# A change to a kernel

A Trainium2 kernel in raw Bass. Each change is traced through the code before it is run; then its result is given, and at the end why.

## The inputs

From the reference program:

~~~python
D_MODEL = 1024
BATCH = 1
SEQ = 256
DEPTH = 1
NORM_EPS = 1e-5
GLA_HEADS = 4
GLA_DK = 128
GLA_DV = 256
GLA_GATE_RANK = 16
GLA_TAU = 16.0
GLA_CHUNK = 64
SWA_Q_HEADS = 16
SWA_KV_HEADS = 2
SWA_GROUP = SWA_Q_HEADS // SWA_KV_HEADS
SWA_HEAD_DIM = 64
SWA_WINDOW = 128
ROPE_THETA = 10000.0
N_EXPERTS = 32
TOP_K = 4
D_FF = D_MODEL
SWIGLU_LIMIT = 7.0
SWIGLU_ALPHA = 1.702
MOE_BLOCK = 256
SPLIT_SIZES = (
    GLA_HEADS * GLA_DK,
    GLA_HEADS * GLA_DK,
    GLA_HEADS * GLA_DV,
    GLA_HEADS * GLA_DV,
    GLA_GATE_RANK,
    SWA_Q_HEADS * SWA_HEAD_DIM,
    SWA_KV_HEADS * SWA_HEAD_DIM,
    SWA_KV_HEADS * SWA_HEAD_DIM,
    D_MODEL,
    D_MODEL,
)
D_IN = sum(SPLIT_SIZES)
kernel_name = "hybrid_gla_swa_sink_moe"
_drawn_inputs = setup_inputs
def setup_inputs(seed: int = 0) -> dict:
    key = jax.random.key(seed)
    ks = jax.random.split(key, 20)
    f32 = jnp.float32
    L = DEPTH
    def nrm(k, shape, scale):
        return jax.random.normal(k, shape, f32) * scale
    return {
        "x": nrm(ks[0], (BATCH, SEQ, D_MODEL), 1.0),
        "g_mix": 1.0 + nrm(ks[1], (L, D_MODEL), 0.02),
        "w_in": nrm(ks[2], (L, D_MODEL, D_IN), D_MODEL ** -0.5),
        "b_in": nrm(ks[3], (L, D_IN), 0.02),
        "w_gla_gate": nrm(ks[4], (L, GLA_GATE_RANK, GLA_HEADS * GLA_DK), GLA_GATE_RANK ** -0.5),
        "b_gla_gate": nrm(ks[5], (L, GLA_HEADS * GLA_DK), 0.5),
        "g_gla_head": 1.0 + nrm(ks[6], (L, GLA_DV), 0.02),
        "w_gla_out": nrm(ks[7], (L, GLA_HEADS * GLA_DV, D_MODEL), (GLA_HEADS * GLA_DV) ** -0.5),
        "sinks": nrm(ks[8], (L, SWA_Q_HEADS), 1.0),
        "w_swa_out": nrm(ks[9], (L, SWA_Q_HEADS * SWA_HEAD_DIM, D_MODEL), (SWA_Q_HEADS * SWA_HEAD_DIM) ** -0.5),
        "w_out": nrm(ks[10], (L, D_MODEL, D_MODEL), D_MODEL ** -0.5),
        "g_ffn": 1.0 + nrm(ks[11], (L, D_MODEL), 0.02),
        "w_router": nrm(ks[12], (L, D_MODEL, N_EXPERTS), D_MODEL ** -0.5),
        "b_router": nrm(ks[13], (L, N_EXPERTS), 0.01),
        "w_e1": nrm(ks[14], (L, N_EXPERTS, D_MODEL, 2 * D_FF), D_MODEL ** -0.5),
        "b_e1": nrm(ks[15], (L, N_EXPERTS, 2 * D_FF), 0.01),
        "w_e2": nrm(ks[16], (L, N_EXPERTS, D_FF, D_MODEL), D_FF ** -0.5),
        "b_e2": nrm(ks[17], (L, N_EXPERTS, D_MODEL), 0.01),
        "g_final": 1.0 + nrm(ks[18], (D_MODEL,), 0.02),
    }
def setup_inputs(seed=0):
    import zlib
    import numpy as np
    out = dict(_drawn_inputs(seed))
    spreads = {}
    factors = {'g_gla_head': 3.36, 'sinks': 3.502, 'b_e1': 8.0, 'b_e2': 8.0, 'g_final': 2.907}
    for name, (base, spread) in spreads.items():
        noise = np.random.default_rng([zlib.crc32(name.encode()), seed]).standard_normal(out[name].shape)
        drawn = base * np.exp(spread * noise) if base else spread * noise
        out[name] = __import__('jax').numpy.asarray(drawn.astype(out[name].dtype))
    for name, factor in factors.items():
        out[name] = (out[name] * factor).astype(out[name].dtype)
    return out
~~~

## The kernel

This version passes the check below. Parts that the changes do not touch are left out, as marked.

~~~python
from contextlib import ExitStack
import numpy as np
import concourse.bass as bass
from concourse import mybir
ALU = mybir.AluOpType
ACT = mybir.ActivationFunctionType
F32 = mybir.dt.float32
F32R = mybir.dt.float32r
BF16 = mybir.dt.bfloat16
U32 = mybir.dt.uint32
I32 = mybir.dt.int32
AX_X = mybir.AxisListType.X
P = 128
D = 1024
SEQ = 256
TT = SEQ // P
KT = D // P
EPS = 1e-5
# ... lines 19 to 30 left out
NE = 32
TOPK = 4
SLOTS = 64
PASSES = SEQ // SLOTS
LIMIT = 7.0
ALPHA = 1.702
FT = D // P
BW = 512
NSLOT = 16
SLOTW = 2048
# ... lines 41 to 44 left out
CHW = 2 * SLOTW
NCHUNK = NSLOT // 2
CH1, CH2 = 4, 2
CH = CH1 + CH2
UNROLL = 4
BY_HALF = 4
AH = BW // 2
F_ORDER = [0, 1, 4, 5, 2, 3, 6, 7]
PLACE = [6, 7, 4, 5, 0, 1, 2, 3, 8, 9, 10, 11]
HELD = len(PLACE)
# ... lines 55 to 71 left out
C_GMIX, C_BQ, C_BK, C_BGA, C_BGB, C_BGATE, C_GFFN, C_BLR = 0, 8, 12, 16, 24, 32, 36, 44
C_EPS = 45
# ... lines 74 to 84 left out
T_THR = T_IOTA + SLOTS
T_HOT = T_THR + PASSES
# ... lines 87 to 106 left out
def program(nc, x, wblk, wskv, wgate, cv, rows, brow, tab, wrout, be1, be2, gfin, wexp, out):
    with ExitStack() as ctx:
# ... lines 109 to 125 left out
        GR = EXT1[:, 0:SLOTW].rearrange("p (i d) -> p i d", i=TT)
        X = EXT1[:, SLOTW:CHW].rearrange("p (i d) -> p i d", i=TT)
        SQ = EXT2[:, 0:SLOTW].rearrange("p (i d) -> p i d", i=TT)
        SQR = EXT2[:, SLOTW:CHW].rearrange("p (i d) -> p i d", i=TT)
        MX = sb("MX", [P, 4 * D])
# ... lines 131 to 140 left out
        BRW = sb("BRW", [P, 2, BW])
# ... lines 142 to 144 left out
        BE1 = sb("BE1", [3 * NE, 2 * D], BF16)
# ... lines 146 to 157 left out
        def col(c, n=1, p=P):
            return CV[0:p, c:c + n]
        def small(a, n):
            return SM[:, a:a + n]
        S_SS, S_VAR, S_SD, S_RS = small(0, 2), small(2, 2), small(4, 2), small(6, 2)
        S_MX = [small(10 + 4 * b, 4) for b in range(2)]
        S_NM = [small(18 + 4 * b, 4) for b in range(2)]
        S_SUM = [small(26 + 4 * b, 4) for b in range(2)]
# ... lines 166 to 169 left out
        S_GS, S_GVAR, S_GSD, S_GRS = (TAB[:, T_COS + 8 * n:T_COS + 8 * n + 8] for n in range(4))
# ... lines 171 to 180 left out
        S_SQ, S_PRE = small(66, 4), small(70, 1)
        DEAD = TAB[:, T_ONE:T_IOTA]
        IDX = [DEAD[:, 608 + 8 * i:616 + 8 * i].bitcast(U32) for i in range(TT)]
        NBI = DEAD[:, 624:625].bitcast(I32)
# ... lines 185 to 199 left out
        AT = DEAD[:, 0:BW]
        OH = AT[:, 0:TT * TOPK * NE].rearrange("p (i k e) -> p i k e", i=TT, k=TOPK)
        OG = OH
        LGP = AT[:, 0:SEQ]
        LG = AT[:, 256:256 + TT * NE].rearrange("p (i e) -> p i e", i=TT)
        BIG = AT[:, 320:320 + TT * NE].rearrange("p (i e) -> p i e", i=TT)
        MK = AT[:, 384:384 + TT * NE // 2].bitcast(BF16).rearrange("p (i e) -> p i e", i=TT)
        SGM = [AT[:, h * AH:(h + 1) * AH] for h in range(2)]
        SELG = AT[:, AH:2 * AH].rearrange("p (i r c) -> p i r c", i=TT, r=2)
        SEL = DEAD[:, BW:BW + SLOTS].bitcast(BF16).rearrange("p (i c) -> p i c", i=TT)
        SELE = DEAD[0:3 * NE, BW + SLOTS:BW + SLOTS + SLOTS // 2].bitcast(BF16)
        END0, END1 = (ring[:, PLACE[c] * CHW:(PLACE[c] + 1) * CHW] for c in range(2))
        GF = END0[:, 0:D]
        XG = END0[:, D:3 * D].rearrange("p (i d) -> p i d", i=TT)
        OUTB = END1[:, 0:2 * D].rearrange("p (i d) -> p i d", i=TT)
        BE1R = HTf[0:NE, :]
        BE2R = HTf[NE:2 * NE, 0:D].rearrange("p (g w) -> p g w", g=2)
        BE2 = BRW[0:3 * NE, :, SEQ:2 * SEQ].bitcast(BF16)
        SELT = BRW[:, 0, 0:SEQ]
        GLU = BRW[:, 1, 0:AH]
        LIN = ROW[:, R_HEAD:R_HEAD + AH]
        XP = [MX[:, n * D:(n + 1) * D].bitcast(BF16).rearrange("p (i d) -> p i d", i=TT) for n in range(3)]
        XTf, Y = MX[:, 3 * D:3 * D + BW], MX[:, 3 * D + BW:4 * D]
        XT = XTf.rearrange("p (k c) -> p k c", k=KT)
        REST = [XTf, Y]
        KVf = KVRAW.rearrange("p i d -> p (i d)")
        KDf = KD.rearrange("p i d -> p (i d)")
# ... lines 227 to 232 stand in the diff
        be_in, gfin_in = sem("be_in"), sem("gfin_in")
        unit_in = [sem(f"unit_in{q}") for q in range(len(W_SLOTS))]
        hi_ready = sem("hi_ready")
        lo_v, lo_p = sem("lo_v"), sem("lo_p")
        first_used = sem("first_used")
        bias_in = [sem(f"bias_in{q}") for q in range(2)]
# ... lines 239 to 256 left out
        rsf, xg_ready, out_a = sem("rsf"), sem("xg_ready"), sem("out_a")
# ... lines 258 to 267 left out
        c3_in, c4_in = sem("c3_in"), sem("c4_in")
        half_used = sem("half_used")
        resid_done, cnt_read = sem("resid_done"), sem("cnt_read")
        chunk_used = sem("chunk_used")
        sel_ready, xg_full, xt_ready = sem("sel_ready"), sem("xg_full"), sem("xt_ready")
        u_read, glu_ready, sgm_ready, act_ready = sem("u_read"), sem("glu_ready"), sem("sgm_ready"), sem("act_ready")
        y_ready, at_full, at_ready = sem("y_ready"), sem("at_full"), [sem(f"at_ready{h}") for h in range(2)]
        selg_ready, selT_full, selT_a, selT_b = sem("selg_ready"), sem("selT_full"), sem("selT_a"), sem("selT_b")
        sele_ready, be1_ready = sem("sele_ready"), sem("be1_ready")
        xp1, rest1, xp2, xp3 = sem("xp1"), sem("rest1"), sem("xp2"), sem("xp3")
        moe_done, xf_ready, ssqf, varf, sdf, out_ready, out_done = (
            sem("moe_done"), sem("xf_ready"), sem("ssqf"), sem("varf"), sem("sdf"), sem("out_ready"), sem("out_done"))
# ... lines 280 to 319 left out
        def _(sp):
            for i in range(TT):
                sp.dma_start(X[:, i, :], x[i * P:(i + 1) * P, :]).then_inc((x_in, x_in1)[i], 16)
            def bias(n):
# ... lines 324 to 341 left out
            for u in range(NU):
# ... lines 343 to 352 left out
                if u == 6:
                    sp.dma_start(WG[0:RANK, :], wgate).then_inc(row_in, 16)
                    sp.dma_start(ROW[:], rows.partition_broadcast(P)).then_inc(row_in, 16)
# ... lines 356 to 372 left out
            def load(c, turn=0):
                s, dst = slot_of(c)
                n = turn * (UNROLL * CH) + c
                sp.wait_ge(chunk_used, n - HELD + 1)
                if n >= NE * CH - 3:
# ... lines 378 to 380 left out
                    sp.dma_start(dst[:, half:CHW], chunk_in(n)[:, half:CHW]).then_inc(rest_in, 16)
# ... lines 382 to 385 left out
                elif c % (UNROLL * CH) == UNROLL * CH - 2:
                    sp.sem_inc(c4_in, 16)
                if c % CH == CH - 1:
                    sp.sem_inc(half_in, 16)
            def load_pair(turn, p0, c):
                even, odd, dst = pair_of(c)
                sp.wait_ge(chunk_used, turn * (UNROLL * CH) + c + 1 - HELD + 1)
# ... lines 393 to 396 left out
                elif c == UNROLL * CH - 2:
                    sp.sem_inc(c4_in, 16)
                if c % CH == CH - 2:
                    sp.sem_inc(half_in, 16)
            def load_body(turn, p0):
                for c in range(0, UNROLL * CH, 2):
# ... lines 403 to 411 left out
            def refill_by_half(n):
                s, dst = slot_of(n + HELD)
                src = chunk_in(n + HELD)
                half = CHW // 2
                sp.wait_ge(half_used, n + 1)
                sp.dma_start(dst[:, 0:half], src[:, 0:half]).then_inc(slot_in[s], 16)
                sp.wait_ge(chunk_used, n + 1)
                sp.dma_start(dst[:, half:CHW], src[:, half:CHW]).then_inc(slot_in[s], 16)
            for n in range(BY_HALF):
                refill_by_half(n)
            for n in range(HELD + BY_HALF, 2 * UNROLL * CH - HELD):
                load(n)
            for c in range(HELD, 2 * HELD, 2):
                load_pair(1, UNROLL * CH // 2, c)
# ... lines 426 to 434 stand in the diff
            with sp.If(passes > 1):
                sp.wait_ge(c3_in, 16 * (NE // UNROLL))
                sp.wait_ge(c4_in, 16 * (NE // UNROLL))
                sp.wait_ge(half_in, 16 * NE)
# ... lines 439 to 445 stand in the diff
                sp.dma_start(out[i * P:(i + 1) * P, BW:D], OUTB[:, i, BW:D]).then_inc(out_done, 16)
                if i == 0:
                    sp.wait_ge(out_a, 1)
                    sp.dma_start(out[0:P, 0:BW], OUTB[:, 0, 0:BW]).then_inc(out_done, 16)
            sp.wait_ge(out_done, 2 * 16 * TT)
        @block.gpsimd
        def _(pool):
# ... lines 453 to 457 left out
            def gr_finish(u):
                n, m = (u - 14) // 2, u % 2
                part = GR[:, m, n * BW:(n + 1) * BW]
                pool.wait_ge(gr_sig, u - 13)
                nc.gpsimd.tensor_tensor(part, part, SIG[:, m * BW:(m + 1) * BW], ALU.mult).then_inc(gr_half, 1)
                pool.wait_ge(gr_half, u - 13)
                pv = part.rearrange("p (h d) -> p h d", h=2)
# ... lines 465 to 485 left out
        def _(pe):
            mm = nc.tensor.matmul
# ... lines 488 to 654 left out
            def gla_scores():
# ... lines 656 to 658 left out
                for h in range(GH):
                    w0, w1, w2 = (w[:, h * SEQ:(h + 1) * SEQ] for w in (W0, W1, W2))
# ... lines 661 to 704 left out
            def part_logits(n):
                for g in range(4):
                    k = 4 * n + g
                    pe.wait_ge(xnT_ready, k // 2 + 1)
                    last = mm(PS[g * NE:(g + 1) * NE, 4, 0:SEQ], WR[:, k, :], xnT[:, k, :], start=(n == 0), stop=(n == 1),
                              skip_group_check=True)
# ... lines 711 to 736 left out
            mm(PS[:, 4, 2 * NE:3 * NE], ones, MK[:, 1, :], start=False, stop=True).then_inc(rank_full, 1)
# ... lines 738 to 743 left out
            def gather():
                for k in range(KT):
                    for n in range(3 * TT):
                        last = mm(PS[:, 7, k * SLOTS:(k + 1) * SLOTS], XP[n // TT][:, n % TT, k * P:(k + 1) * P],
                                  SEL[:, n % TT, :], start=(n == 0), stop=(n == 3 * TT - 1))
                last.then_inc(xg_full, 1)
            def scatter(i):
                for n in range(2):
                    rows = slice(n * SLOTS, (n + 1) * SLOTS)
                    last = mm(bk(2 * i + n), SELT[rows, i * P:(i + 1) * P], Y[rows, :],
                              start=False, stop=True, skip_group_check=True)
                return last
            def both_halves(b, lhsT, rhs, start, stop):
                for g in range(2):
                    last = mm(PS[g * SLOTS:(g + 1) * SLOTS, b, :], lhsT, rhs[:, g * 512:(g + 1) * 512],
                              start=start, stop=stop)
                return last
# ... lines 761 to 764 left out
            gather()
            pe.wait_ge(be1_ready, 1)
            pe.wait_ge(be2_ready, 1)
            pe.wait_ge(cnt_read, 1)
            pe.wait_ge(xs_ready, 1)
            def activation_t(h):
# ... lines 771 to 781 stand in the diff
            def chunk(turn, n):
                s, data = slot_of(n)
                per_turn = UNROLL * CH // HELD
                halves = 1 if s in HALVED and not (turn is FIRST and n < HELD) else 0
                pe.wait_ge(slot_in[s], 16 * (turn * per_turn + n // HELD + 1 + halves))
                return data
            def final_chunk(turns, n):
                s, data = slot_of(n)
                per_turn = UNROLL * CH // HELD
# ... lines 791 to 793 left out
            def first_product(w, c, halfway=None, early=False):
                for kk in range(4):
# ... lines 796 to 798 left out
                    last = both_halves(4 + c // 2, XT[:, k, :], w[:, kk * D:(kk + 1) * D], False, k == KT - 1)
                    if early and kk == 1:
                        last.then_inc(half_used, 1)
                return last
            def expert_start(turn, j):
                e = turn * UNROLL + j
                pe.wait_ge(sele_ready, e + 1)
                pe.wait_ge(selT_a, e + 1)
# ... lines 807 to 825 stand in the diff
                pe.wait_ge(selg_ready, e + 1)
                for i in range(TT):
                    last = nc.tensor.transpose(PS[:, 4, AH + i * P:AH + (i + 1) * P], SELG[:, i], ident)
                last.then_inc(selT_full, 1)
            def expert_end(done, weights, successor=True, halves=None, early=False):
                if successor:
                    pe.wait_ge(sel_ready, done + 1)
                    gather()
                w = weights(3)
# ... lines 835 to 859 stand in the diff
                    if j < UNROLL - 1:
                        expert_end(turn * UNROLL + j + 1, lambda c: chunk(turn, j * CH + c), early=turn is FIRST and j == 0)
            def end_of_turn(turns, successor=True):
                expert_end(turns * UNROLL, lambda c: final_chunk(turns, (UNROLL - 1) * CH + c), successor, 16 * turns)
            turn_of(FIRST)
            pe.wait_ge(np_ready, 1)
            passes = pe.value_load(NBI[0:1, 0:1], min_val=1, max_val=PASSES)
            with pe.Fori(1, passes * (NE // UNROLL)) as turn:
# ... lines 868 to 879 stand in the diff
            steps = [0]
            def link(ins):
                steps[0] += 1
                ins.then_inc(act_step, 1)
                act.wait_ge(act_step, steps[0])
            def split(u):
# ... lines 886 to 888 left out
                fn(h_unit(u, True), w_unit(u), ACT.Copy).then_inc(hi_ready, 1)
            act.dma_start(TAB[:, 0:T_SWA], tab[:, 0:T_SWA]).then_inc(ident_in, 16)
            act.dma_start(CV[:], cv).then_inc(cv_in, 16)
            def preload(func):
                fn(S_PRE, TAB[:, T_ID:T_ID + 1], func).then_inc(act_step, 1)
# ... lines 894 to 896 left out
            preload(ACT.Sqrt)
            for i in range(TT):
                act.wait_ge((x_in, x_in1)[i], 16)
                fn(SQ[:, i, :], X[:, i, :], ACT.Square, accum_out=S_SS[:, i:i + 1]).then_inc(ssq0, 1)
            act.wait_ge(var0, 1)
            fn(S_SD, S_VAR, ACT.Sqrt).then_inc(sd0, 1)
            split(0)
            for a in range(4):
                act.wait_ge(ht_raw, 2 * (a + 1))
                fn(HT_R[:, 2 * a:2 * a + 2, :], HTL[:, 2 * a:2 * a + 2, :], ACT.Copy).then_inc(ht_hi, 1)
# ... lines 907 to 912 left out
            fn(LRT[0:RANK, :], PS[0:RANK, 3, 0:SEQ], ACT.Copy).then_inc(lr_ready, 1)
            def feature_major(i, dst, c, func):
                for half in range(2):
                    u = 2 * i + half
                    act.wait_ge(pj_full[u % NPJ], u // NPJ + 1)
                    for f in range(2):
                        n = 2 * half + f
                        last = fn(dst[half][:, f * SEQ:(f + 1) * SEQ], PS[:, u % NPJ, f * SEQ:(f + 1) * SEQ], func,
                                  bias=col(c + n))
                    last.then_inc(pj_free[u % NPJ], 1)
            act.wait_ge(z_full, 1)
            for h in range(GH):
                fn(TMP[:, h * SEQ:(h + 1) * SEQ], PS[:, 6 + h // 2, (h % 2) * SEQ:(h % 2 + 1) * SEQ], ACT.Identity,
                   bias=col(C_BGATE + h)).then_inc(z_ready, 1)
# ... lines 927 to 930 left out
            fn(W1, W1, ACT.Ln, bias=1.0).then_inc(gate_sp, 1)
# ... lines 932 to 934 left out
            for a in range(2):
                act.wait_ge(qt_full, a + 1)
                fn(qT[:, 2 * a:2 * a + 2, :], PS[:, 4 + a, :].rearrange("p (k t) -> p k t", k=2), ACT.Copy).then_inc(qt_cp, 1)
            split(13)
            def swa_exp(n):
# ... lines 940 to 942 left out
                for hh in range(HG):
                    fn(SS[:, q, hh, 0:ns], SS[:, q, hh, 0:ns], ACT.Exp, bias=S_NM[q][:, hh:hh + 1],
                       accum_out=S_SUM[q][:, hh:hh + 1])
                fn(S_ES[q], S_DS[q], ACT.Exp).then_inc(sw_exp, 1)
# ... lines 947 to 951 left out
            def gr_sigmoid(u):
# ... lines 953 to 956 left out
                fn(SIG[:, m * BW:(m + 1) * BW], GR[:, m, n * BW:(n + 1) * BW], ACT.Sigmoid).then_inc(gr_sig, 1)
            def block_decays():
# ... lines 959 to 962 left out
                fn(v0[:, :, P:SEQ], b0[:, :, P:SEQ], ACT.Exp, scale=1.0 / TAU).then_inc(decay_out, 1)
                for n, w in ((2, W1), (3, W2)):
                    act.wait_ge(decay_in, n)
                    fn(w, w, ACT.Exp, scale=1.0 / TAU).then_inc(decay_out, 1)
            def near_decays():
                act.wait_ge(decay_in, 4)
                act.wait_ge(decay_out, 1)
                fn(B, TMP, ACT.Exp, scale=1.0 / TAU).then_inc(decay_out, 1)
                act.wait_ge(decay_out, 4)
                fn(TMP, TMP, ACT.Exp, scale=-1.0 / TAU).then_inc(decay_out, 1)
# ... lines 973 to 984 left out
            def high_t(dst, full, done):
                for a in range(4):
                    act.wait_ge(full, a + 1)
                    fn(dst[:, 2 * a:2 * a + 2, :], PS[:, 4 + a, :].rearrange("p (k t) -> p k t", k=2), ACT.Copy).then_inc(done, 1)
# ... lines 989 to 996 left out
            for h in range(GH):
                act.wait_ge(gla_o, h + 1)
                act.wait_ge(gla_sq, TT * h)
                for i in range(TT):
                    fn(PS[:, 3, i * GDV:(i + 1) * GDV], PS[:, 4 + h, i * GDV:(i + 1) * GDV], ACT.Square,
                       accum_out=S_GS[:, TT * h + i:TT * h + i + 1]).then_inc(gla_sq, 1)
            act.wait_ge(gla_var, 1)
            fn(S_GSD, S_GVAR, ACT.Sqrt).then_inc(gla_sd, 1)
# ... lines 1005 to 1012 left out
            for c in range(2):
                act.wait_ge(mix_ready, c + 1)
                fn(MIX2[0][:, 2 * c:2 * c + 2, :].rearrange("p k t -> p (k t)"), MIX[c], ACT.Copy).then_inc(mix_hi, 1)
            split(NU - 3)
            split(NU - 2)
            for c in range(2, 4):
                act.wait_ge(mix_ready, c + 1)
                fn(MIX2[0][:, 2 * c:2 * c + 2, :].rearrange("p k t -> p (k t)"), MIX[c], ACT.Copy).then_inc(mix_hi, 1)
# ... lines 1021 to 1024 left out
            def square(q):
                evacuated(act, 2 * NB - 4 + q)
                n, i = q // 2, q % 2
                fn(x_part(XP[0], q), x_part(X, q), ACT.Square, accum_out=S_SQ[:, 2 * i + n:2 * i + n + 1]).then_inc(ssq1, 1)
            def high(q):
                fn(x_part(XP[0], q), x_part(X, q), ACT.Copy).then_inc(xp1, 1)
            def middle(q):
                act.wait_ge(rest1, q + 1)
                fn(x_part(XP[1], q), REST[q % 2], ACT.Copy).then_inc(xp2, 1)
# ... lines 1034 to 1040 left out
            fn(S_SD, S_SS, ACT.Sqrt, scale=1.0 / D, bias=col(C_EPS)).then_inc(sd1, 1)
            middle(2 * TT - 1)
            for i in range(TT):
                act.wait_ge(top_ready, i + 1)
                fn(S_EG[i], S_V8[i][:, 0:TOPK], ACT.Exp, bias=S_NV[i], accum_out=S_ES4[i]).then_inc(eg_ready, 1)
            act.wait_ge(np_ready, 1)
            passes = act.value_load(NBI[0:1, 0:1], min_val=1, max_val=PASSES)
            with act.Fori(0, passes) as b:
                with act.Fori(0, NE) as e:
                    done = b * NE + e
                    for h in range(2):
                        part = slice(h * AH, (h + 1) * AH)
                        act.wait_ge(glu_ready, done * 2 + h + 1)
                        fn(SGM[h], GLU, ACT.Sigmoid, scale=ALPHA).then_inc(sgm_ready, 1)
                        act.wait_ge(at_full, done * 2 + h + 1)
                        if h == 0:
                            act.wait_ge(selT_full, done + 1)
                        fn(AT[:, part], bk(4 + h, AH), ACT.Copy).then_inc(at_ready[h], 1)
                        if h == 0:
# ... lines 1060 to 1083 stand in the diff
        def _(dve):
            v = nc.vector
            steps = [0]
            def link(ins):
                steps[0] += 1
                ins.then_inc(dve_step, 1)
                dve.wait_ge(dve_step, steps[0])
            def mean_eps(ssq, var, n, count_sem, count, done):
                dve.wait_ge(count_sem, count)
                v.tensor_scalar(var, ssq, 1.0 / n, EPS, ALU.mult, ALU.add).then_inc(done, 1)
# ... lines 1094 to 1096 left out
            mean_eps(S_SS, S_VAR, D, ssq0, TT, var0)
            dve.wait_ge(sd0, 1)
            link(v.reciprocal(S_RS, S_SD))
            dve.wait_ge(ident_in, 16)
            for i in range(TT):
                v.tensor_scalar(DIAG[:, i * P:(i + 1) * P], ident, S_RS[:, i:i + 1], None, ALU.mult).then_inc(diag_ready, 1)
            dve.wait_ge(cv_in, 16)
            dve.wait_ge(rsr_full, 1)
            link(v.tensor_copy(RSR, PS[:, 3, 0:SEQ]))
            for a in range(4):
                dve.wait_ge(xt_full, a + 1)
                for k in range(2 * a, 2 * a + 2):
                    v.scalar_tensor_tensor(HTL[:, k, :], PS[:, 4 + a, (k % 2) * SEQ:(k % 2 + 1) * SEQ],
                                           col(C_GMIX + k), RSR, ALU.mult, ALU.mult).then_inc(ht_raw, 1)
# ... lines 1111 to 1123 left out
            def bias_part(part, dst, raw, base, done):
                places = [dst[(base + n) % 3 * NE:((base + n) % 3 + 1) * NE] for n in range(3)]
                if part == 2:
                    v.tensor_copy(places[0], raw).then_inc(done, 1)
# ... lines 1128 to 1148 left out
            def rotate(src, dst, n, i, done):
# ... lines 1150 to 1162 left out
                last.then_inc(done, 1)
                dve.wait_ge(done, i + 1)
# ... lines 1165 to 1237 left out
            v.tensor_copy(KTT[:].rearrange("p g t -> p (g t)"), bk(3)).then_inc(kt_ready, 1)
# ... lines 1239 to 1310 left out
            def rest_t(pair, full, done):
                dve.wait_ge(full, 4)
                for a in range(4):
# ... lines 1314 to 1318 left out
                    v.tensor_tensor(pair[1][:, 2 * a:2 * a + 2, :], PS[:, 4 + a, :].rearrange("p (k t) -> p k t", k=2), hi,
                                    ALU.subtract).then_inc(done, 1)
# ... lines 1321 to 1356 left out
            for i in (13, 14):
                for half in range(2):
# ... lines 1359 to 1361 left out
                    v.tensor_tensor(MIX[c], bk(u % NPJ), MIX[c], ALU.mult).then_inc(pj_free[u % NPJ], 1)
# ... lines 1363 to 1375 left out
            for i in (15, 16):
                for half in range(2):
# ... lines 1378 to 1380 left out
                    v.tensor_tensor(GB[c], bk(u % NPJ), GB[c], ALU.mult).then_inc(pj_free[u % NPJ], 1)
                    evacuated(dve, u)
                    v.tensor_tensor(MIX[c], MIX[c], GB[c], ALU.add).then_inc(mix_ready, 1)
# ... lines 1384 to 1392 left out
            v.memset(SELT[0:SLOTS, :], 0.0).then_inc(selT_a, 1)
            v.memset(SELT[SLOTS:P, :], 0.0).then_inc(selT_b, 1)
            gffn = col(C_GFFN, KT)
            for i in (17, 18):
                for m in range(TT):
# ... lines 1398 to 1400 left out
                    v.tensor_tensor(xs, bk(u % NPJ), xs, ALU.add).then_inc(pj_free[u % NPJ], 1)
# ... lines 1402 to 1406 left out
            v.tensor_reduce(S_SS, S_SQ.rearrange("p (i n) -> p i n", i=TT), AX_X, ALU.add).then_inc(var1, 1)
# ... lines 1408 to 1431 left out
            v.tensor_reduce(MK, OH.rearrange("p i k e -> p i e k"), AX_X, ALU.max).then_inc(mask_ready, 1)
            dve.wait_ge(mask_ready, 1)
            v.tensor_scalar(BIG, MK, -1e6, 1e6, ALU.mult, ALU.add)
            link(v.tensor_copy(S_RP[:, :, 1:2], left))
            link(v.tensor_tensor(S_RP[:, :, 2:3], left, S_RP[:, :, 1:2], ALU.subtract))
            dve.wait_ge(rank_full, 1)
            link(v.tensor_tensor(RK[:, :, 0:NE], BIG, PS[:, 4, 0:TT * NE].rearrange("p (i e) -> p i e", i=TT), ALU.add))
            x_bank = PS[:, 7, :].rearrange("p (k c) -> p k c", k=KT)
            def scale_bank(b):
                return PS[:, b, 0:SLOTS].unsqueeze(1).broadcast_to([P, KT, SLOTS])
            iota = TAB[:, T_IOTA:T_IOTA + SLOTS].unsqueeze(1).broadcast_to([P, TT, SLOTS])
            iota2 = TAB[:, T_IOTA:T_IOTA + SLOTS].unsqueeze(1).unsqueeze(1).broadcast_to([P, TT, 2, SLOTS])
            def spread(a):
                return a.broadcast_to([P, a.shape[1], SLOTS])
            def spread2(a):
                return a.unsqueeze(3).broadcast_to([P, TT, 2, SLOTS])
            def hot(a):
                return TAB[0:3 * NE, a].broadcast_to([3 * NE, SLOTS])
# ... lines 1450 to 1452 left out
            v.tensor_copy(SELE, hot(slice(T_HOT, T_HOT + 1))).then_inc(sele_ready, 1)
            v.tensor_reduce(S_CNT, PS[:, 4, 2 * NE:3 * NE], AX_X, ALU.max).then_inc(cnt_read, 1)
            dve.wait_ge(xp3, 2 * TT)
            dve.wait_ge(rsb_full, 1)
            v.tensor_tensor(XT, scale_bank(5), spread(gffn.unsqueeze(2)), ALU.mult).then_inc(xs_ready, 1)
# ... lines 1458 to 1464 stand in the diff
            link(last)
            dve.wait_ge(cnt_read, 1)
            link(v.tensor_scalar(S_CMP, TAB[:, T_THR:T_THR + PASSES], S_CNT, None, ALU.is_lt))
            link(v.tensor_reduce(S_NP, S_CMP, AX_X, ALU.add))
            v.tensor_copy(NBI[:], S_NP).then_inc(np_ready, 1)
            dve.wait_ge(eg_ready, TT)
            for i in range(TT):
                last = v.reciprocal(S_RG[i], S_ES4[i])
            link(last)
            for i in range(TT):
                last = v.tensor_scalar(S_GT[i], S_EG[i], S_RG[i], None, ALU.mult)
            link(last)
            gates = SM[:, 44:44 + 4 * TT].rearrange("p (i k) -> p i k", i=TT)
            link(v.tensor_tensor(OG, OH, gates.unsqueeze(3).broadcast_to(top), ALU.mult))
            link(v.tensor_reduce(GT_, OG.rearrange("p i k e -> p i e k"), AX_X, ALU.add))
            v.memset(LIN, 0.0).then_inc(act_ready, 1)
            dve.wait_ge(np_ready, 1)
            passes = dve.value_load(NBI[0:1, 0:1], min_val=1, max_val=PASSES)
            with dve.Fori(0, passes) as b:
                with dve.Fori(0, NE) as e:
                    done = b * NE + e
# ... lines 1486 to 1492 stand in the diff
                        n = done * 2 + h + 1
                        dve.wait_ge(chunk_used, done * CH + 2 * (h + 1))
                        dve.wait_ge(act_ready, n)
                        v.tensor_scalar(GLU, PS[:, 4 + h, 0:AH], LIMIT, None, ALU.min).then_inc(glu_ready, 1)
                        v.tensor_scalar(LIN, PS[:, 4 + h, AH:BW], -LIMIT, LIMIT, ALU.max, ALU.min).then_inc(u_read, 1)
                        dve.wait_ge(glu_ready, n)
                        dve.wait_ge(u_read, n)
                        v.scalar_tensor_tensor(LIN, LIN, 1.0, GLU, ALU.add, ALU.mult).then_inc(lin_ready, 1)
# ... lines 1501 to 1503 left out
                        if h == 0:
                            dve.wait_ge(selT_full, done + 1)
                            dve.wait_ge(scattered, done + 1)
                            dve.wait_ge(at_ready[0], done + 1)
                            v.tensor_copy(SELT[SLOTS:P, :], PS[SLOTS:P, 4, AH:AH + SEQ]).then_inc(selT_b, 1)
                    dve.wait_ge(xg_full, done + 2)
                    v.tensor_tensor(XT, x_bank, spread(gffn.unsqueeze(2)), ALU.mult).then_inc(xs_ready, 1)
# ... lines 1511 to 1532 stand in the diff
    from concourse.bass_utils import run_bass_kernel_spmd
    f = {k: np.asarray(a) for k, a in inputs.items()}
    x = f["x"].reshape(SEQ, D)
    w_in, b_in = f["w_in"][0], f["b_in"][0]
    at = {}
# ... lines 1538 to 1542 left out
    def units(w):
        return w.reshape(2, KH, P, -1).transpose(0, 2, 1, 3).reshape(2, P, -1)
# ... lines 1545 to 1551 left out
    def feature_columns(a):
        return a.reshape(-1, P).T
# ... lines 1554 to 1556 left out
    for c, a in ((C_GMIX, f["g_mix"][0]), (C_BQ, b_in[at["gq"]:at["gq"] + 512]), (C_BK, b_in[at["gk"]:at["gk"] + 512]),
                 (C_BGA, b_in[at["ga"]:at["ga"] + D]), (C_BGB, b_in[at["gb"]:at["gb"] + D]),
                 (C_BGATE, f["b_gla_gate"][0]), (C_GFFN, f["g_ffn"][0])):
        cv[:, c:c + a.size // P] = feature_columns(a)
    cv[:, C_EPS] = EPS
    brow = np.zeros((len(BIAS_ROWS), BW), np.float32)
    for n, name in enumerate(BIAS_ROWS):
        if name == "skv":
            brow[n, 0:KVW] = b_in[s0:s0 + KVW]
            brow[n, KVW:SKVW] = b_in[lr0:lr0 + RANK]
        else:
            c = at[name[:2]] + int(name[2]) * BW
            brow[n] = b_in[c:c + BW]
# ... lines 1570 to 1576 stand in the diff
        "wskv": units(np.concatenate([w_in[:, s0:s0 + KVW], w_in[:, lr0:lr0 + RANK]], axis=1)),
        "wgate": f["w_gla_gate"][0],
        "cv": cv,
        "rows": rows,
        "brow": brow,
        "tab": tables(),
        "wrout": f["w_router"][0].reshape(KT, P, NE).transpose(1, 0, 2),
        "be1": f["b_e1"][0].reshape(NE, 2, 2, AH, 2).transpose(0, 2, 1, 4, 3).reshape(NE, 2 * D),
        "be2": f["b_e2"][0],
        "gfin": f["g_final"][None, :],
        "wexp": np.concatenate([w1, w2], axis=1).reshape(NE * CH // 2, 2, P, CHW).transpose(0, 2, 1, 3).reshape(-1, P, 2 * CHW),
# ... lines 1588 to 1591 left out
    out = nc.dram_tensor("out", (SEQ, D), F32, kind="ExternalOutput").ap()
    program(nc, *args, out)
    res = run_bass_kernel_spmd(nc, [arrays], core_ids=[0])
    return res.results[0]["out"].reshape(1, SEQ, D)
~~~

## The check

Each version is built for the chip and then run in the instruction-level simulator with its race detector on. The run must end, and the outputs must be finite and agree with the reference within bounds. A version can fail by a data race, a semaphore race, a deadlock, NaN or inf, wrong values, a read of memory that it has not written, or a refusal by the build. The simulator fills memory that was never written with NaN and refuses most reads of bytes that still belong to an earlier tile.

## Change 1, to the kernel above

~~~diff
--- before.py
+++ after.py
@@ -227,6 +227,7 @@
         MIX = [SIG[:, 0:BW], SIG[:, BW:D], KVf, KDf]
         GB = [PTf[:, 0:BW], PTf[:, BW:D], PTf[:, D:D + BW], KTf]
         PS = ctx.enter_context(nc.psum_tensor("PS", [P, 8, 512], F32))
+        Y_BANK = [6, 5]
         def bk(b, w=512, p=P):
             return PS[0:p, b, 0:w]
         x_in, ident_in, tab_in, cv_in, row_in = sem("x_in"), sem("ident_in"), sem("tab_in"), sem("cv_in"), sem("row_in")
@@ -426,9 +427,9 @@
             last = NE // UNROLL - 1
             with sp.Fori(2, last) as i:
                 load_body(i, i * (UNROLL * CH // 2))
-            for c in range(0, UNROLL * CH - CH, 2):
+            for c in range(0, CH, 2):
                 load_pair(last, last * (UNROLL * CH // 2), c)
-            for c in range(UNROLL * CH - CH, UNROLL * CH):
+            for c in range(CH, UNROLL * CH):
                 load(c, last)
             sp.wait_ge(np_ready, 1)
             passes = sp.value_load(NBI[0:1, 0:1], min_val=1, max_val=PASSES)
@@ -439,7 +440,7 @@
                 with sp.Fori(1, passes) as b:
                     with sp.Fori(0, NE // UNROLL) as i:
                         load_body(b * (NE // UNROLL) + i, i * (UNROLL * CH // 2))
-            sp.wait_ge(y_ready, passes * NE)
+            sp.wait_ge(y_ready, passes * (2 * NE))
             sp.dma_start(GF, gfin.partition_broadcast(P)).then_inc(gfin_in, 16)
             for i in range(TT):
                 sp.wait_ge(out_ready, i + 1)
@@ -771,11 +772,24 @@
                 for q in range(2):
                     last = nc.tensor.transpose(PS[:, 4 + h, q * P:(q + 1) * P], LIN[:, q * P:(q + 1) * P], ident)
                 last.then_inc(at_full, 1)
-            def second(w, places):
+            def second(w, c, places):
                 for n in places:
                     f = F_ORDER[n]
                     o = (2 * (f % 4) + f // 4) * SLOTS
-                    last = both_halves(6, AT[:, o:o + SLOTS], w[:, n % 4 * D:(n % 4 + 1) * D], False, n == FT - 1)
+                    for g in range(2):
+                        last = mm(PS[g * SLOTS:(g + 1) * SLOTS, Y_BANK[c], 0:AH], AT[:, o:o + SLOTS],
+                                  w[:, (2 * n + g) * AH:(2 * n + g + 1) * AH], start=False, stop=(n == FT - 1))
+                return last
+            def second_bias(c):
+                for g in range(2):
+                    last = mm(PS[g * SLOTS:(g + 1) * SLOTS, Y_BANK[c], 0:AH], SELE, BE2[:, g, c * AH:(c + 1) * AH],
+                              start=True, stop=False)
+                return last
+            def scatter_part(i, c):
+                for n in range(2):
+                    rows = slice(n * SLOTS, (n + 1) * SLOTS)
+                    last = mm(PS[:, 2 * i + n, c * AH:(c + 1) * AH], SELT[rows, i * P:(i + 1) * P],
+                              Y[rows, c * AH:(c + 1) * AH], start=False, stop=True, skip_group_check=True)
                 return last
             FIRST = 0
             HALVED = [place(n) for n in range(BY_HALF)]
@@ -807,19 +821,17 @@
                 pe.wait_ge(selT_b, e + 1)
                 if not (turn is FIRST and j == 0):
                     pe.wait_ge(xt_ready, e + 1)
-                for h in range(2):
-                    both_halves(4 + h, SELE, BE1[:, h * D:(h + 1) * D], True, False)
+                both_halves(4, SELE, BE1[:, 0:D], True, False)
                 if turn is FIRST and j == 0:
                     pe.wait_ge(xt_ready, 1)
                 early = turn is FIRST and j == 0
                 last = first_product(chunk(turn, j * CH + 0), 0, early=early)
-                pe.wait_ge(y_ready, e + 1)
-                for g in range(2):
-                    last = mm(PS[g * SLOTS:(g + 1) * SLOTS, 6, :], SELE, BE2[:, g, :], start=True, stop=False)
-                last.then_inc(chunk_used, 1)
+                pe.wait_ge(y_ready, 2 * e + 2)
+                second_bias(0).then_inc(chunk_used, 1)
                 scatter(0)
                 first_product(chunk(turn, j * CH + 1), 1, early=early).then_inc(chunk_used, 1)
                 scatter(1).then_inc(scattered, 1)
+                both_halves(5, SELE, BE1[:, D:2 * D], True, False)
                 first_product(chunk(turn, j * CH + 2), 2, early=early).then_inc(chunk_used, 1)
                 pe.wait_ge(act_ready, 2 * e + 2)
                 activation_t(0)
@@ -835,25 +847,32 @@
                 first_product(w, 3, (lambda: pe.wait_ge(c3_in, halves)) if halves is not None else None, early).then_inc(chunk_used, 1)
                 w = weights(CH1)
                 pe.wait_ge(at_ready[0], done)
-                last = second(w, range(2))
+                last = second(w, 0, range(4))
                 if not successor:
                     last.then_inc(rsb_full, 1)
                 pe.wait_ge(act_ready, 2 * done + 1)
                 activation_t(1)
-                if halves is not None:
-                    pe.wait_ge(c4_in, halves)
-                second(w, range(2, 4)).then_inc(chunk_used, 1)
                 if successor:
                     pe.wait_ge(selT_a, done + 1)
                     pe.wait_ge(selT_b, done + 1)
                     gather_scale(4)
+                if halves is not None:
+                    pe.wait_ge(c4_in, halves)
+                pe.wait_ge(at_ready[1], done)
+                second_bias(1)
+                second(w, 0, range(4, FT)).then_inc(chunk_used, 1)
                 w = weights(CH1 + 1)
-                pe.wait_ge(at_ready[1], done)
-                last = second(w, range(4, 6))
+                last = second(w, 1, range(4))
                 if not successor:
                     last.then_inc(xg_full, 1)
+                    pe.wait_ge(selT_a, done + 1)
+                    pe.wait_ge(selT_b, done + 1)
+                    pe.wait_ge(y_ready, 2 * done + 1)
+                    for i in range(TT):
+                        last = scatter_part(i, 0)
+                    last.then_inc(moe_done, 1)
                 pe.wait_ge(half_in, 16 * done)
-                second(w, range(6, FT)).then_inc(chunk_used, 1)
+                second(w, 1, range(4, FT)).then_inc(chunk_used, 1)
             def turn_of(turn):
                 for j in range(UNROLL):
                     expert_start(turn, j)
@@ -868,12 +887,9 @@
                 end_of_turn(turn)
                 turn_of(turn)
             end_of_turn(passes * (NE // UNROLL), successor=False)
-            total = passes * NE
-            pe.wait_ge(y_ready, total + 1)
-            pe.wait_ge(selT_a, total + 1)
-            pe.wait_ge(selT_b, total + 1)
+            pe.wait_ge(y_ready, passes * (2 * NE) + 2)
             for i in range(TT):
-                scatter(i).then_inc(moe_done, 1)
+                scatter_part(i, 1).then_inc(moe_done, 1)
         @block.scalar
         def _(act):
             fn = nc.scalar.activation
@@ -1060,24 +1076,22 @@
                             act.wait_ge(scattered, done + 1)
                             fn(SELT[0:SLOTS, :], PS[0:SLOTS, 4, AH:AH + SEQ], ACT.Copy).then_inc(selT_a, 1)
             preload(ACT.Sqrt)
-            def squares(i):
-                act.wait_ge(moe_done, i + 1)
-                for n in range(2):
-                    fn(OUTB[:, i, n * BW:(n + 1) * BW], bk(2 * i + n), ACT.Square,
-                       accum_out=S_SQ[:, 2 * i + n:2 * i + n + 1]).then_inc(ssqf, 1)
-            def root(i):
-                act.wait_ge(varf, i + 1)
-                fn(S_SD[:, i:i + 1], S_VAR[:, i:i + 1], ACT.Sqrt).then_inc(sdf, 1)
+            def squares(i, c):
+                act.wait_ge(moe_done, 1 + c * (i + 1))
+                fn(OUTB[:, i, c * BW:(c + 1) * BW].rearrange("p (n w) -> p n w", n=2),
+                   PS[:, 2 * i:2 * i + 2, c * AH:(c + 1) * AH], ACT.Square,
+                   accum_out=S_SQ[:, 2 * i + c:2 * i + c + 1]).then_inc(ssqf, 1)
             def first_half(i):
-                act.wait_ge(rsf, i + 1)
-                act.wait_ge(xg_ready, 2 * i + 1)
+                act.wait_ge(rsf, 1)
+                act.wait_ge(xg_ready, TT + i + 1)
                 fn(OUTB[:, i, 0:BW], XG[:, i, 0:BW], ACT.Copy, scale=S_RS[:, i:i + 1]).then_inc(out_a, 1)
-            squares(0)
-            root(0)
-            squares(1)
-            first_half(0)
-            root(1)
-            first_half(1)
+            for c in range(2):
+                for i in range(TT):
+                    squares(i, c)
+            act.wait_ge(varf, 1)
+            fn(S_SD, S_SS, ACT.Sqrt, scale=1.0 / D, bias=col(C_EPS)).then_inc(sdf, 1)
+            for i in range(TT):
+                first_half(i)
             act.wait_ge(out_a, TT)
             act.dma_start(out[P:2 * P, 0:BW], OUTB[:, 1, 0:BW]).then_inc(out_done, 16)
         @block.vector
@@ -1458,7 +1472,8 @@
             dve.wait_ge(xs_ready, 1)
             dve.wait_ge(xg_full, 1)
             v.tensor_tensor(XT, x_bank, XT, ALU.mult).then_inc(xt_ready, 1)
-            v.memset(Y, 0.0).then_inc(y_ready, 1)
+            for c in range(2):
+                v.memset(Y[:, c * AH:(c + 1) * AH], 0.0).then_inc(y_ready, 1)
             v.memset(RK[:, :, PASSES * NE:PASSES * NE + 1], 1e6)
             for b in range(1, PASSES):
                 last = v.tensor_scalar(RK[:, :, b * NE:(b + 1) * NE], RK[:, :, 0:NE], float(-b * SLOTS), None, ALU.add)
@@ -1486,7 +1501,6 @@
                     dve.wait_ge(chunk_used, done * CH + 1)
                     v.tensor_tensor(SEL, iota, spread(RK[:, :, bass.ds(done + 1, 1)]), ALU.is_equal).then_inc(sel_ready, 1)
                     v.tensor_tensor(SELG, iota2, spread2(RK[:, :, bass.ds(done, 1)]), ALU.is_equal).then_inc(selg_raw, 1)
-                    v.tensor_copy(SELE, hot(bass.ds(T_HOT + (e + 1) % NE, 1))).then_inc(sele_ready, 1)
                     dve.wait_ge(selg_raw, done + 1)
                     v.tensor_tensor(SELG, SELG, spread2(GT_[:, :, bass.ds(e, 1)]), ALU.mult).then_inc(selg_ready, 1)
                     for h in range(2):
@@ -1511,22 +1525,26 @@
                     dve.wait_ge(xs_ready, done + 2)
                     dve.wait_ge(rsb_full, done + 2)
                     v.tensor_tensor(XT, scale_bank(4), XT, ALU.mult).then_inc(xt_ready, 1)
-                    dve.wait_ge(chunk_used, done * CH + CH)
-                    v.tensor_copy(Y, bk(6)).then_inc(y_ready, 1)
+                    for c in range(2):
+                        dve.wait_ge(chunk_used, done * CH + CH1 + 1 + c)
+                        v.tensor_copy(Y[:, c * AH:(c + 1) * AH], PS[:, Y_BANK[c], 0:AH]).then_inc(y_ready, 1)
+                        if c == 0:
+                            v.tensor_copy(SELE, hot(bass.ds(T_HOT + (e + 1) % NE, 1))).then_inc(sele_ready, 1)
             dve.wait_ge(gfin_in, 16)
+            def part(a, c):
+                return a.rearrange("p (n c w) -> p c n w", n=2, c=2)[:, c]
+            for c in range(2):
+                for i in range(TT):
+                    dve.wait_ge(moe_done, 1 + c * (i + 1))
+                    dve.wait_ge(ssqf, 2 * c + i + 1)
+                    v.tensor_tensor(part(XG[:, i, :], c), PS[:, 2 * i:2 * i + 2, c * AH:(c + 1) * AH], part(GF, c),
+                                    ALU.mult).then_inc(xg_ready, 1)
+            v.tensor_reduce(S_SS, S_SQ.rearrange("p (i n) -> p i n", i=TT), AX_X, ALU.add).then_inc(varf, 1)
+            dve.wait_ge(sdf, 1)
+            v.reciprocal(S_RS, S_SD).then_inc(rsf, 1)
+            dve.wait_ge(rsf, 1)
+            dve.wait_ge(xg_ready, 2 * TT)
             for i in range(TT):
-                dve.wait_ge(moe_done, i + 1)
-                for n in range(2):
-                    dve.wait_ge(ssqf, 2 * i + max(n, i) + 1)
-                    if n == 1 - i:
-                        link(v.tensor_tensor(S_SS[:, i:i + 1], S_SQ[:, 2 * i:2 * i + 1], S_SQ[:, 2 * i + 1:2 * i + 2], ALU.add))
-                        v.tensor_scalar(S_VAR[:, i:i + 1], S_SS[:, i:i + 1], 1.0 / D, EPS, ALU.mult, ALU.add).then_inc(varf, 1)
-                    v.tensor_tensor(XG[:, i, n * BW:(n + 1) * BW], bk(2 * i + n), GF[:, n * BW:(n + 1) * BW],
-                                    ALU.mult).then_inc(xg_ready, 1)
-                dve.wait_ge(sdf, i + 1)
-                v.reciprocal(S_RS[:, i:i + 1], S_SD[:, i:i + 1]).then_inc(rsf, 1)
-                dve.wait_ge(rsf, i + 1)
-                dve.wait_ge(xg_ready, 2 * i + 2)
                 v.tensor_scalar(OUTB[:, i, BW:D], XG[:, i, BW:D], S_RS[:, i:i + 1], None, ALU.mult).then_inc(out_ready, 1)
 def kernel(**inputs):
     import concourse.bacc as bacc
@@ -1570,7 +1588,7 @@
     sinks = f["sinks"][0].reshape(QH // HG, 2, 2).transpose(0, 2, 1).reshape(-1)
     rows = np.concatenate([sinks, f["g_gla_head"][0], f["b_router"][0]])[None, :]
     w1 = f["w_e1"][0].reshape(NE, 2, 4, P, 2, 2, AH, 2).transpose(0, 5, 1, 3, 2, 4, 7, 6).reshape(NE, CH1, P, CHW)
-    w2 = f["w_e2"][0].reshape(NE, FT, P, D)[:, F_ORDER].reshape(NE, CH2, 4, P, D).transpose(0, 1, 3, 2, 4).reshape(NE, CH2, P, CHW)
+    w2 = f["w_e2"][0].reshape(NE, FT, P, 2, CH2, AH)[:, F_ORDER].transpose(0, 4, 2, 1, 3, 5).reshape(NE, CH2, P, CHW)
     arrays = {
         "x": x,
         "wblk": np.concatenate([units(columns(n)) for n in BLOCKS if n != "skv"]),
~~~

### Trace

1. The diff in order.
 - `Y_BANK = [6, 5]`: the second product is split into 256-column parts, part 0 in bank 6, part 1 in bank 5.
 - SP: in the last turn, chunks 0..5 load in pairs and 6..23 singly. The `y_ready` threshold becomes `passes * (2 * NE)`.
 - PE helpers: `second(w, c, places)`, `second_bias(c)`, `scatter_part(i, c)`.
 - `expert_start`: the bank 5 bias moves after `scatter(1)`, and `y_ready` is waited at `2 * e + 2`.
 - `expert_end`: new order; `gather_scale(4)` comes earlier; the last expert scatters part 0 and raises `moe_done`.
 - PE tail: scatters part 1 only.
 - ACT tail: `squares(i, c)` over two banks, one root.
 - DVE: two `Y` memsets, a later `SELE` update, two `Y` copies, and a tail looping over c then i.
 - Host: `w2` layout.

2. Weight layout. `w2` becomes (NE, c, P, FT, g, 256), and a row is 8*2*256 = 4096 = CHW. The kernel reads `w[:, (2*n+g)*AH:(2*n+g+1)*AH]`; n = 7, g = 1 ends at 4096. The output column is g*512 + c*256, which matches `BE2[:, g, c * AH:(c + 1) * AH]` and `Y[:, c*AH:...]`. For n = 0..3, F_ORDER gives 0, 1, 4, 5, so o = 0, 128, 64, 192: AT half 0. For n = 4..7, o is 256, 384, 320, 448: half 1. The values agree.

3. Could a half-loaded chunk be read? `second(w, 0, range(4))` reads columns 0..2047 of chunk 4 and then `c4_in` is waited. `second(w, 1, range(4))` reads the same span of chunk 5 before `half_in`. The old calls `range(2)` and `range(4, 6)` read exactly those spans, so the split loads still cover them.

4. SP counts. In the last turn the old code raised `half_in` at pairs c = 4, 10, 16 and load 23. The new one does so at pair 4 and loads 11, 17, 23: four again. `c4_in` is still raised once. The slot increments inside `load` and `load_pair` are partly left out; both forms already alternate on the same slots in the passing code, with one chunk counted per slot.

5. Is the ring slot of `GF` free at the new threshold? For one pass the wait is 64. Two memsets plus two copies for each of experts 0..30 give 2 + 62 = 64. PLACE[0] and PLACE[1] were last read by chunks 180 and 181, which belong to expert 30. Its Y copies follow their `chunk_used`, so the slots are free.

6. Is `SELE` overwritten before `second_bias(1)` reads it? DVE now writes it after `dve.wait_ge(chunk_used, done * CH + CH1 + 1)`. That increment sits on `second(w, 0, range(4, FT))`, issued after `second_bias(1)`. The Trainium skill's TensorE page says matmuls start and complete in program order, so the read is over. The next expert waits `sele_ready, e + 1`: closed.

7. Bank 5 within an expert. The first product goes there, DVE reads it for GLU and LIN, `act_ready` releases `activation_t(1)`, and ACT copies it and raises `at_ready[1]`. PE waits on that before `second_bias(1)` with start=True. The next expert's bias in bank 5 follows `y_ready >= 2e+2`: 2 for expert 0, 4 for expert 1, 64 for expert 31, each covering both earlier copies. Bank 6 is covered by the same wait. `gather_scale(4)` still follows both selT waits and at_ready[0], so the bank 4 readers are finished.

8. Deadlock at the last expert? DVE needs `xg_full` 33: one initial gather, 31 successors, and one on `second(w, 1, range(4))` make 33. Then DVE copies part 0 on `chunk_used` 191, giving `y_ready` 65 = 2*32 + 1, which PE awaits. selT_a and selT_b reach 33. PE then finishes part 1, `chunk_used` 192 leads to `y_ready` 66, and the tail wait of 66 passes. No cycle appears.

9. The tail on PE, one pass. `scatter_part(0, 0)` and `scatter_part(1, 0)` write columns 0:256 of banks 0..3, and `moe_done` becomes 1. After `pe.wait_ge(y_ready, passes * (2 * NE) + 2)`, PE issues `scatter_part(i, 1)`, writing columns 256:512 of the same banks 0..3 on all 128 partitions.

10. The readers between. ACT `squares(0, 0)` waits `moe_done` 1 and reads `PS[:, 0:2, 0:256]`; `squares(1, 0)` waits the same value and reads banks 2, 3. DVE for c = 0 waits `moe_done` 1 and `ssqf` 1 or 2, then reads banks 0, 1 and 2, 3. What makes PE hold `scatter_part(0, 1)` until these reads end? Its only new wait is `y_ready` 66. No PE wait on `ssqf` or `xg_ready` is printed at this place, and the printed tail goes directly from the wait to the scatters.

11. Does `y_ready` 66 imply the reads indirectly? It is raised by DVE's copy of Y part 1. DVE's c = 0 products come after that copy in DVE's program, after `gfin_in`, so the signal releases PE before those reads begin. ACT's squares do not feed that copy either. Hence PE writes bank 0 columns 256:512 with no order against DVE reading bank 0 columns 0:256. The columns are disjoint, but the Trainium skill's PSUM page makes two engines on one bank and quadrant a collision even at different columns, with no arbitration. The passing code respects this: ACT waits `selT_full` before reading bank 4 columns 0:256, while the transposes write columns 256:512.

12. In time the overlap is near. After the last Y copy, both PE's four scatters and DVE's first product become ready, provided the gain DMA has landed, and it was issued an expert earlier.

13. A second pair: `squares(0, 1)` waits `moe_done` 2 and reads banks 0, 1. DVE's c = 0, i = 0 product of those banks may still run, since ACT never waits for `xg_ready` there. DVE's later `ssqf` waits order it after ACT's squares, not ACT's squares after its reads. This is another unordered pair in one bank.

14. The rest of the tail: `varf`, `sdf`, `rsf` order S_SS, S_SD and S_RS; `xg_ready` at TT + i + 1 covers both parts of row tile i for `first_half`; OUTB columns are rewritten only after the squares. S_SQ index 2i + c matches the reduction.

15. Arithmetic, loads and counts hold. What stands is the unordered sharing of banks 0..3 between the part 1 scatter and the part 0 reads by ACT and DVE. No semaphore closes it on any schedule, so the forecast is a PSUM bank conflict, reported as a data race.

Verdict before the run: it fails with a data race (chance of passing: 7 in 100).

### Result

The version failed with a data race.

~~~text
PsumBankConflict: PSUM bank conflict (core 0): PE WRITE(PS) and the earlier DVE READ(PS) both use PSUM bank 0, partitions 0-31, and nothing orders them: the earlier instruction is DVE instruction #856 and engine PE is only synchronized with DVE instructions through #855.
Prior Instruction I-5075 : DVE TensorTensor wait:S[ssqf]>=1 out=[dt.float32@ring_set+25600:[[32768, 128], [512, 2], [1, 256]]] in=[dt.float32@PS_set:[[4096, 128], [512, 2], [1, 256]], dt.float32@ring_set+24576:[[32768, 128], [512, 2], [1, 256]]] op=AluOpType.mult  update:S[xg_ready]++1
Current Instruction I-3930 :  PE Matmult wait:S[y_ready]>=R[PE_tmp_3927] out=[dt.float32@PS_set+256:[[4096, 128], [1, 256]]] in=[dt.float32@MX_set+3840:[[4096, 64], [1, 256]], dt.float32@BRW_set:[[1024, 64], [1, 128]]] start_tensor_calc=False stop_tensor_calc=True tile_size=(64, 128) tile_position=(0, 0) 
~~~

## Trying a fix

Steps 10 and 11 found it: I-5075 is DVE's part 0 product on banks 0 and 1 (instruction #856, raising `xg_ready`), I-3930 is `scatter_part(0, 1)`. Its `y_ready` wait covers DVE only through #855. Waiting on `xg_ready` per row tile also closes step 13's pair.

~~~diff
--- before.py
+++ after.py
@@ -890,4 +890,5 @@
             pe.wait_ge(y_ready, passes * (2 * NE) + 2)
             for i in range(TT):
+                pe.wait_ge(xg_ready, i + 1)
                 scatter_part(i, 1).then_inc(moe_done, 1)
         @block.scalar
~~~

DVE raises `xg_ready` to i + 1 only after its part 0 read of row tile i, itself behind `ssqf` i + 1, so both readers precede the scatter. `squares(i, 1)` follows through `moe_done`. No cycle appears: those products need only `moe_done` 1, part 0 squares and `gfin_in`, none behind the new wait. Later `xg_ready` increments follow in DVE order. The remaining risk is a tail fault that the early stop hid. Chance of passing: 90 in 100.

The patched version passed the check.

The run confirms that the patch cures the fault in the simulator; the patched version was not run on a chip. The wait adds only needed order: bank pairs 0, 1 and 2, 3 are released separately. It gives up overlapping a row tile's part 1 scatter with that tile's part 0 reads, and that scatter now also follows `gfin_in` through DVE. The early part 0 scatter stays. No other place to mend shows in the printed lines.

## Why change 1 failed

The deciding rule comes from the Trainium skill's PSUM page and from the message: two engines that use one bank and quadrant must be ordered, even at different columns.

Before the change `scatter(i)` filled both banks of a row tile completely before its `moe_done` increment, and PE wrote neither bank afterwards. The readers therefore had no later PE write to meet.

A chip would be harmed if the accesses overlap: that page reports a collision error, with colliding reads mostly wrong. That overlap was not run on a chip.

The trace in hindsight. The forecast was right. Step 11 decided it: `y_ready` 66 comes from a DVE copy that precedes the product. Steps 9 and 10 gave the accesses that the message names.

The recount agrees on thresholds 64, 65 and 66, `chunk_used` 191 and 192, and `xg_full` 33.

Step 4 rested partly on left-out slot increments. The pass of the patched version settles that doubt for the check only, along with the deadlock question of step 8 and the layout of step 2.

Step 13's second pair was real in the failing code. The patched version does not have it: `moe_done` 2 now follows `xg_ready` 1, so `squares(0, 1)` starts after DVE's product.

To carry over. When an output bank is written in column parts so that readers of the first part can start early, check that the writer of the next part is ordered after the reads by every other engine of the same bank and quadrant, directly or through another engine, and that the signal it waits on comes after those reads. Two engines that both read that bank and quadrant need an order between them too.
